# A change to a kernel

A Trainium2 kernel in Tile. Each change is traced through the code before it is run; then its result is given, and at the end why.

## The inputs

From the reference program:

~~~python
D_MODEL = 2048
BATCH = 1
SEQ = 256
DEPTH = 1
MLA_HEADS = 8
MLA_Q_RANK = 512
MLA_KV_RANK = 512
MLA_NOPE_DIM = 128
MLA_ROPE_DIM = 64
MLA_V_DIM = 128
MLA_QK_DIM = MLA_NOPE_DIM + MLA_ROPE_DIM
MLA_V_COLS = MLA_HEADS * MLA_V_DIM
ROPE_THETA = 10000.0
DIFF_HEADS = 4
DIFF_QK_DIM = 128
DIFF_V_DIM = 2 * DIFF_QK_DIM
DIFF_QK_COLS = DIFF_HEADS * 2 * DIFF_QK_DIM
DIFF_V_COLS = DIFF_HEADS * DIFF_V_DIM
D_FF = 5632
IN_SPLIT_SIZES = (MLA_Q_RANK, MLA_KV_RANK, MLA_ROPE_DIM, DIFF_QK_COLS, DIFF_QK_COLS, DIFF_V_COLS, D_MODEL, D_MODEL)
IN_COLS = sum(IN_SPLIT_SIZES)
BLOCK_Q = 128
LN_EPS = 1e-5
RMS_EPS = 1e-6
ALPHA = (2 * DEPTH) ** 0.25
BETA = (8 * DEPTH) ** -0.25
kernel_name = 'hybrid_mla_diffattn_macaron_deepnorm'
~~~

The reference program's inputs, by name, type and shape:

~~~text
x: float32 [1, 256, 2048]
positions: int32 [1, 256]
ln1_g: float32 [1, 2048]
ln1_b: float32 [1, 2048]
ffn1_w_gate: float32 [1, 2048, 5632]
ffn1_w_up: float32 [1, 2048, 5632]
ffn1_w_down: float32 [1, 5632, 2048]
w_in: float32 [1, 2048, 8256]
mla_q_norm_g: float32 [1, 512]
mla_w_uq: float32 [1, 512, 1536]
mla_kv_norm_g: float32 [1, 512]
mla_w_uk: float32 [1, 512, 1024]
mla_w_uv: float32 [1, 512, 1024]
diff_lambda_q1: float32 [1, 128]
diff_lambda_k1: float32 [1, 128]
diff_lambda_q2: float32 [1, 128]
diff_lambda_k2: float32 [1, 128]
diff_subln_g: float32 [1, 256]
w_branch_mla: float32 [1, 1024, 2048]
w_branch_diff: float32 [1, 1024, 2048]
w_out: float32 [1, 2048, 2048]
ln2_g: float32 [1, 2048]
ln2_b: float32 [1, 2048]
ffn2_w_gate: float32 [1, 2048, 5632]
ffn2_w_up: float32 [1, 2048, 5632]
ffn2_w_down: float32 [1, 5632, 2048]
ln3_g: float32 [1, 2048]
ln3_b: float32 [1, 2048]
~~~

## The kernel

This version passes the check below. Parts that the changes do not touch are left out, as marked.

~~~python
import heapq
import math
from collections import deque
from contextlib import ExitStack
import concourse.bass as bass
import concourse.tile as tile
from concourse import mybir
from concourse.masks import make_identity
from concourse._compat import with_exitstack
F32 = mybir.dt.float32
F32R = mybir.dt.float32r
I32 = mybir.dt.int32
AF = mybir.ActivationFunctionType
ALU = mybir.AluOpType
AX = mybir.AxisListType
P = 128
T = 256
D = 2048
DFF = 5632
KD = D // P
KF = DFF // P
RANK = 512
ROPE = 64
HALF = ROPE // 2
MH = 8
DH = 4
DV = 256
G = 2
SLOTS = 41
LAG = 7
RING = 10
PRIOR = 300
WARM = 16
ALPHA = 2.0 ** 0.25
LN_EPS = 1e-5
RMS_EPS = 1e-6
LAMBDA_INIT = 0.8 - 0.6 * math.exp(-0.0)
MLA_SCALE = 192 ** -0.5
DIFF_SCALE = 128 ** -0.5
SLOPES = [2.0 ** (-2.0 * (h + 1)) for h in range(DH)]
NEG = -3.0e38
MAGIC = 12582912.0
INV_2PI = 0.15915494309189535
HALF_PI = math.pi / 2.0
PI_LO = 3.1415925
def _parts_of_2pi():
    parts, rest = [6.25], 2.0 * math.pi - 6.25
    for _ in range(6):
        q = 2.0 ** (math.floor(math.log2(rest)) - 5)
        c = math.floor(rest / q) * q
        parts.append(c)
        rest -= c
    return parts
@with_exitstack
def layer_kernel(ctx: ExitStack, tc: tile.TileContext, a: dict, out: bass.AP):
    nc = tc.nc
    V, S, GP, PE = nc.vector, nc.scalar, nc.gpsimd, nc.tensor
    const = ctx.enter_context(tc.tile_pool(name="const", bufs=1))
    wpool = ctx.enter_context(tc.tile_pool(name="wpool", bufs=1))
    apool = ctx.enter_context(tc.tile_pool(name="apool", bufs=1))
    small = ctx.enter_context(tc.tile_pool(name="small", bufs=1))
    psum = ctx.enter_context(tc.tile_pool(name="psum", bufs=1, space=bass.MemoryType.PSUM))
    uid = [0]
    def nm(s):
        uid[0] += 1
        return f"{s}_{uid[0]}"
    def act_tile(shape, dt=F32, name="act"):
        return apool.tile(shape, dt, tag="act", name=nm(name), bufs=SLOTS)
    def tmp_tile(shape, name="tmp", dt=F32):
        return small.tile(shape, dt, tag="tmp", name=nm(name), bufs=6)
    def sm(n, name="sm", dt=F32):
        return small.tile([P, n], dt, tag="sm", name=nm(name), bufs=24)
    def mm_bank(name="mm"):
        return psum.tile([P, 512], F32, tag="bank", name=nm(name), bufs=8)
    def tr_bank(name="tr"):
        return mm_bank(name)
    ident = const.tile([P, P], F32, name="ident")
    make_identity(nc, ident)
    warm = tr_bank()
    mask = const.tile([P, 384], F32, name="mask")
    zero = mask[:, 0:P]
    V.memset(zero, 0.0)
    for i in range(WARM):
        PE.matmul(warm[:, 0:P], zero, zero, start=True, stop=True)
    todo = []
    step = [0]
    def later(n, fn):
        uid[0] += 1
        heapq.heappush(todo, (step[0] + n, uid[0], fn))
    def tick():
        step[0] += 1
        while todo and todo[0][0] <= step[0]:
            heapq.heappop(todo)[2]()
    def flush():
        while todo:
            heapq.heappop(todo)[2]()
    class Acts:
        def __init__(self, name, kept=()):
            self.name = name
            self.kept = kept
            self.tiles = {}
            self.ready = set()
            self.raws = {}
            self.forms = {}
        def raw(self, q):
            if q not in self.raws:
                self.raws[q] = act_tile([P, 2, 512], F32, self.name + "raw")
            return self.raws[q]
        def quad(self, q, b):
            if (q, b) not in self.tiles:
                self.tiles[q, b] = act_tile([P, 2, 4, P], F32R, self.name)
            t = self.tiles[q, b]
            return t[:, 0], t[:, 1]
        def put(self, q, b, src, i0=0, n=4):
            hi, lo = self.quad(q, b)
            hi, lo = hi[:, i0:i0 + n, :], lo[:, i0:i0 + n, :]
            if len(src.shape) == 4:
                hi, lo = (v.rearrange("p k (i c) -> p k i c", i=4) for v in (hi, lo))
            split(hi, lo, src)
            self.ready.update((4 * q + i0 + i, b) for i in range(n))
        def at(self, which, k, b):
            assert (k, b) in self.ready, (self.name, k, b)
            return self.tiles[k // 4, b][:, which, k % 4, :]
        def sevens(self, d, blocks=False):
# ... lines 125 to 127 left out
            def k_first(v):
                return v.rearrange("p (k i c) -> p k i c", k=4, i=4) if blocks else v
            def of_raw(r, b):
                return r[:, b, :].rearrange("p (i k c) -> p k i c", i=4, k=4) if blocks else r[:, b, :]
            def keep(p, hi, lo):
                at[p] = [v.rearrange("p (k t) -> p k t", k=4) for v in (hi, lo)]
            def sums():
                a0, a1, c0, c1 = (of_raw(r, b) for r in (ra, rc) for b in range(2))
                fa = st["a"] = act_tile([P, 2, 512], F32, "fa")
                fb = st["b"] = act_tile([P, 2, 512], F32, "fb")
                f5, f6, f7, f3 = (k_first(f[:, i, :]) for f in (fa, fb) for i in range(2))
                for out, in0, in1 in ((f5, a1, c1), (f7, a1, a0), (f6, a0, f5), (f3, c0, f6)):
                    V.tensor_tensor(out=out, in0=in0, in1=in1, op=ALU.subtract)
            def pair(src, p0, p1):
                hi, lo = (act_tile([P, 2, 512], F32R, "xs") for _ in range(2))
                if src is None and blocks:
                    for b in range(2):
                        split(k_first(hi[:, b, :]), k_first(lo[:, b, :]), of_raw(rc, b))
                else:
                    split(hi, lo, rc if src is None else src)
                for i, p in enumerate((p0, p1)):
                    keep(p, hi[:, i, :], lo[:, i, :])
            def minus():
                t = act_tile([P, 2, 512], F32R, "xs")
                n = tmp_tile([P, 512], "neg")
                S.mul(k_first(n), of_raw(ra, 0), -1.0)
                split(t[:, 0, :], t[:, 1, :], n)
                keep(1, t[:, 0, :], t[:, 1, :])
            return [minus, lambda: pair(None, 2, 4), sums, lambda: pair(st["a"], 5, 6), lambda: pair(st["b"], 7, 3)]
    def split(hi, lo, src):
        S.copy(hi, src)
        V.tensor_tensor(out=lo, in0=src, in1=hi.bitcast(F32), op=ALU.subtract)
# ... lines 160 to 163 left out
    def set_ring(n):
        while len(ring) > n:
            ring.pop(0)
        while len(ring) < n:
            ring.insert(0, [act_tile([P, 1024], F32R, "wring") for _ in range(2)])
    def catch_up(n):
        while len(behind) > n:
            behind.popleft()()
    def advance(n_loaded, n_prepared):
        moved = True
        while moved:
            moved = False
            if len(loaded) > n_loaded:
                prep, now, later_on = loaded.popleft()
                prep()
                prepared.append((now, later_on))
                moved = True
            if len(prepared) > n_prepared:
                now, later_on = prepared.popleft()
                now()
                behind.append(later_on or (lambda: None))
                catch_up(lag[0])
                tick()
                moved = True
    def look(n_loaded, n_prepared):
        ahead[:] = [n_loaded, n_prepared]
        advance(n_loaded, n_prepared)
    doing, making = [], []
    def unit(load, prep, now, later_on=None):
        if load is not None:
            load()
        todo_prep = [*making, prep]
        todo_now = [*doing, now]
        making.clear()
        doing.clear()
        loaded.append((lambda: [f() for f in todo_prep], lambda: [f() for f in todo_now], later_on))
        advance(*ahead)
    def next_pair():
        assert len(ring) > len(prepared) + lag[0], (len(ring), len(prepared), lag[0])
        catch_up(len(ring) - 1)
        pair = ring.pop(0)
        ring.append(pair)
        return pair
    def products(o, xs, pair, first, last):
        wh, wl = pair
        whole = [(x, wh[:, g, :]) for g, (xh, xl) in enumerate(xs) for x in (xh, xl)]
        whole += [(xh, wl[:, g, :]) for g, (xh, _) in enumerate(xs)]
        for i, (x, w) in enumerate(whole):
            PE.matmul(o, x, w, start=first and i == 0, stop=last and i == len(whole) - 1, skip_group_check=True)
    def project(w, x, k_tiles, width, done, k0=0, hook=None):
        banks = [None, None]
        units = k_tiles // G
        def half(b, j, pair):
            if j == 0:
                banks[b] = mm_bank()
            ks = [k0 + j * G + g for g in range(G)]
            products(banks[b][:, :width], [(x.at(0, k, b), x.at(1, k, b)) for k in ks], pair, j == 0, j == units - 1)
            if j == units - 1:
                done(b, banks[b])
        def one(j):
            st = {}
            def load():
                st["raw"] = wpool.tile([P, G * width], F32, tag="raw", name=nm("raw"), bufs=4)
                nc.sync.dma_start(st["raw"], w[j])
            def prep():
                pair = [t[:, :G * width] for t in next_pair()]
                split(*pair, st["raw"])
                st["pair"] = [t.rearrange("p (g n) -> p g n", g=G) for t in pair]
            return load, prep, lambda: half(0, j, st["pair"]), lambda: half(1, j, st["pair"])
# ... lines 233 to 236 left out
    PLACES = {"chain": {1: "X", 6: "X", 7: "X", 5: "Z", 2: "Y", 4: "W", 3: "Z", (0, 0): "Y", (0, 1): "W",
# ... lines 238 to 242 left out
    class Plan:
        def __init__(self):
            self.items, self.before, self.attached, self.made = [], {}, {}, {}
        def at(self, i, fn, inline=False):
            assert i >= 0, i
            (self.before if inline else self.attached).setdefault(i, []).append(fn)
        def ahead_of(self, i, fn):
            self.made.setdefault(i, []).append(fn)
        def run(self):
            for i, item in enumerate(self.items):
                for f in self.before.get(i, ()):
                    f()
                making.extend(self.made.get(i, ()))
                doing.extend(self.attached.get(i, ()))
                item()
    def one_lag():
        lag[0] = 0
        catch_up(0)
        set_ring(6)
        look(3, 4)
    class Pair:
        def __init__(self, x, ws, kind, widths=(512, 512)):
            self.x, self.w, self.kind, self.widths = x, ws, kind, widths
            self.places = PLACES[kind]
            self.banks = {}
            self.blocks = {}
            self.seen = set()
            self.k0 = 0
        def bank(self, what):
            n = self.places[what]
            first = n not in self.banks
            if first:
                self.banks[n] = mm_bank()
            return self.banks[n], first
        def seven(self, d, p, then=None):
            fresh = {1: ("A", 0, 0), 2: ("E", 0, 2), 3: ("D", 1, 2)}
            src = {1: "A", 5: "A", 6: "A", 4: "A", 2: "E", 3: "D", 7: "D"}[p]
            joins = {6: "D", 4: "E"}
            adds = {1: "A", 6: "D"}
            def one(s):
                st = {}
                def load():
                    n, n0, o = fresh[p]
                    t = self.blocks[n, s] = act_tile([P, 1024], F32, "sraw")
                    nc.sync.dma_start(t, self.w[n0][4 * d + o + s])
                def prep():
                    t = self.blocks[src, s]
                    if p in joins:
                        V.tensor_tensor(out=t, in0=t, in1=self.blocks[joins[p], s], op=ALU.add)
                    pair = next_pair()
                    split(*pair, t)
                    st["pair"] = [v.rearrange("p (g n) -> p g n", g=G) for v in pair]
                    if p in adds:
                        nc.gpsimd.dma_start(self.blocks[adds[p], s], self.w[1][4 * d + s], accum_op=ALU.add)
                def now():
                    o, first = self.bank(p)
                    xh, xl = self.x.forms[d][p]
                    products(o, [(xh[:, 2 * s + g], xl[:, 2 * s + g]) for g in range(G)], st["pair"], first, s == 1)
                    if s == 1 and then is not None:
                        then()
                unit(load if p in fresh else None, prep, now)
            return [lambda s=s: one(s) for s in range(2)]
        def plain(self, n, j, then=None, apart=False):
            return [lambda: self.plain_unit(n, j, then, apart)]
        def plain_unit(self, n, j, then, apart):
            st = {}
            width = self.widths[n]
            def load():
                st["raw"] = wpool.tile([P, G * width], F32, tag="raw", name=nm("raw"), bufs=4)
                nc.sync.dma_start(st["raw"], self.w[n][j])
            def prep():
                pair = [v[:, :G * width] for v in next_pair()]
                split(*pair, st["raw"])
                st["pair"] = [v.rearrange("p (g n) -> p g n", g=G) for v in pair]
            def half(b):
                o, first = self.bank((n, b))
                ks = [self.k0 + 2 * j + g for g in range(G)]
                products(o[:, :width], [(self.x.at(0, k, b), self.x.at(1, k, b)) for k in ks], st["pair"], first, True)
                if then is not None:
                    then(b)
            if apart:
                unit(load, prep, lambda: half(0), lambda: half(1))
            else:
                unit(load, prep, lambda: (half(0), half(1)))
    def snapshots():
        ts = [act_tile([P, 2, 512], F32, "snap") for _ in range(2)]
        return [t[:, i, :] for t in ts for i in range(2)]
    ORDER = (1, 2, None, 5, None, 3, 6, None, 4, 7, None)
    EVEN = (1, None, 2, None, 3, None, 5, None, (6, 0), None, (6, 1), None, 4, None, 7)
    def weave(order, sevens, plains):
        plains = list(plains)
        sparse = len(plains) < order.count(None)
        r, seen = [], 0
        for i in order:
            if i is None:
                seen += 1
                if not sparse or seen % 2 == 0:
                    r.append(plains.pop(0))
            elif isinstance(i, int):
                r += sevens[i]
            else:
                r.append(sevens[i[0]][i[1]])
        return r + plains
    def group(x, w0, w1, done):
        pr = Pair(x, (w0, w1), "chain")
        bk = pr.banks
        end = KD // G
        st = {}
        def snap(i, n):
            def f():
                if "t" not in st:
                    st["t"] = snapshots()
                S.copy(st["t"][i], bk[n])
            return f
        def last0(b):
            done(0, b, bk["YW"[b]], st["t"][2 * b], ALU.subtract)
        def last1(b):
            if b == 0:
                done(1, 0, bk["Z"], st["t"][1], ALU.add)
            else:
                done(1, 1, bk["X"], st["t"][3], ALU.add)
        thens = {1: snap(0, "X"), 6: snap(1, "X"), 7: snap(2, "X"), 5: snap(3, "Z")}
        sevens = {p: pr.seven(0, p, thens.get(p)) for p in range(1, 8)}
        plains = [f for n, last in enumerate((last0, last1)) for j in range(4, end)
                  for f in pr.plain(n, j, last if j == end - 1 else None)]
        return weave(ORDER, sevens, plains)
    def opening(x, ws, done, widths=(512, 512)):
        pr = Pair(x, ws, "open", widths)
        end = KD // G
        def last(n):
            return lambda b: done(n, b, pr.banks[("YW", "ZV", "XQ")[n][b]])
        return [f for q in range(KD // 4) for n in range(len(ws)) for j in (2 * q, 2 * q + 1)
                for f in pr.plain(n, j, last(n) if j == end - 1 else None, True)]
    def rows_to_quad(src, b, x, q, gain=None, shift=None):
        t = tr_bank()
        for i in range(4):
            PE.transpose(t[:, i * P:(i + 1) * P], src[:, i * P:(i + 1) * P], ident)
        if gain is not None:
            full = x.raw(q)[:, b, :] if q in x.kept else tmp_tile([P, 512], "full")
            for i in range(4):
                k = 4 * q + i
                S.activation(full[:, i * P:(i + 1) * P], t[:, i * P:(i + 1) * P], AF.Identity,
                             bias=shift[:, k:k + 1], scale=gain[:, k:k + 1])
            t = full
        x.put(q, b, t.rearrange("p (i t) -> p i t", i=4))
    def rstd(v, eps, n, between=None):
        ve = sm(n, "ve")
        V.tensor_scalar(out=ve, in0=v, scalar1=eps, scalar2=None, op0=ALU.add)
        sd = sm(n, "sd")
        S.activation(sd, ve, AF.Sqrt, scale=4.0)
        w = sm(n, "w")
        V.tensor_scalar(out=w, in0=v, scalar1=eps, scalar2=-4.0, op0=ALU.add, op1=ALU.mult)
# ... lines 395 to 399 left out
        if n == 1:
            V.scalar_tensor_tensor(out=t, in0=y, scalar=w, in1=y, op0=ALU.mult, op1=ALU.mult)
        else:
            y2 = sm(n, "y2")
            V.tensor_tensor(out=y2, in0=y, in1=y, op=ALU.mult)
# ... lines 405 to 407 left out
        return f
    def halves(residual, prior, gap, got, done=None, raw=False):
        rows = {}
        def row(i, h):
            t = rows[i, h] = act_tile([P, 1024], F32, "gb")
            nc.gpsimd.dma_start(t, prior[i][0:1, h * 1024:(h + 1) * 1024].partition_broadcast(P))
            later(6, lambda: S.mul(t, t, ALPHA))
        def fetch(b, h):
            t = act_tile([P, 1024], F32, "z")
            nc.gpsimd.dma_start(t, residual[b, :, h * 1024:(h + 1) * 1024])
            got(b, h, t)
            if raw:
                later(8, lambda: S.mul(t, t, ALPHA))
            if prior is None:
                return
            for i, op in ((0, ALU.mult), (1, ALU.add)):
                later(7 + i, lambda i=i, op=op: V.tensor_tensor(out=t, in0=t, in1=rows[i, h], op=op))
            if done is not None:
                later(9, lambda: done(b, h, t))
        n = 0
        for h in range(2):
            jobs = [] if prior is None else [lambda i=i, h=h: row(i, h) for i in range(2)]
            for f in jobs + [lambda b=b, h=h: fetch(b, h) for b in range(2)]:
                later(n, f)
                n += gap
    def polish(res, prior):
        def back(b, h, t):
            nc.gpsimd.dma_start(res[b, :, h * 1024:(h + 1) * 1024], t)
        halves(res, prior, 12, lambda b, h, t: None, back)
    class LayerNorm:
        def __init__(self, scale, residual, last, each, x=None, cols=None, prior=None, raw=False):
# ... lines 439 to 441 left out
            if cols is not None:
                self.cols = [small.tile([P, KD], F32, tag="cols", name=nm("cols"), bufs=4) for _ in range(2)]
# ... lines 444 to 446 left out
            self.z = [[None, None], [None, None]]
            def got(b, h, t):
                self.z[b][h] = t
            halves(residual, prior, 8 if prior is None else 3, got, raw=raw)
            self.rows = last
            self.gb = None
            self.stats = [small.tile([P, 4, 6], F32, tag="bn", name=nm("bn"), bufs=4) for _ in range(2)]
        def take_row(self, i, h):
            if self.gb is None:
                self.gb = [[None, None], [None, None]]
            t = self.gb[i][h] = act_tile([P, 1024], F32, "gb")
            nc.gpsimd.dma_start(t, self.rows[i][0:1, h * 1024:(h + 1) * 1024].partition_broadcast(P))
        def at(self, c, b):
            return self.z[b][c // 2][:, (c % 2) * 512:(c % 2) * 512 + 512]
        def join(self, c, b, src, sign):
            z = self.at(c, b)
            V.scalar_tensor_tensor(out=z, in0=src, scalar=sign * self.scale, in1=z, op0=ALU.mult, op1=ALU.add)
        def evac(self, c, b, bank):
            z = self.at(c, b)
            with tc.high_priority(offset=PRIOR):
                if self.scale == 1.0:
                    V.tensor_tensor(out=z, in0=bank, in1=z, op=ALU.add)
                else:
                    V.scalar_tensor_tensor(out=z, in0=bank, scalar=self.scale, in1=z,
                                           op0=ALU.mult, op1=ALU.add)
# ... lines 472 to 484 left out
                def center(c):
                    V.scalar_tensor_tensor(out=zs[c], in0=zs[c], scalar=mv[:, 0:1], in1=gs[c],
                                           op0=ALU.subtract, op1=ALU.mult)
# ... lines 488 to 500 left out
        def turn(self, b):
            def one(c):
                rows_to_quad(self.at(c, b), b, self.x, c, *self.cols)
            if b == 0:
                for c in range(4):
                    catch_up(3 - c)
                    one(c)
                lag[0] = 0
            else:
                for c in range(4):
                    later(4 + c, lambda c=c: one(c))
                lag[0] = LAG
    def ffn(n, x, wgu, wdn, residual, rows, each, first=None, nxt=None, cols=None, prior=None):
        hb = {}
        hT = dram.tile([KF // 4, 2, P, 512], F32, name=f"hT{n}")
        def put_h(b, q):
            t = tmp_tile([P, 512], "blocks")
            V.transpose(t, hb[b, q])
            for i in range(4):
                nc.gpsimd.dma_start(hT[q, b].rearrange("(g r) (i f) -> i r g f", g=4, i=4)[i],
                                    t[32 * i:32 * (i + 1), :].rearrange("r (g f) -> r g f", g=4))
        def half(c, b, up, gate):
            q = c // 2
            sg = tmp_tile([P, 256], "sg")
            S.activation(sg, gate, AF.Silu)
            if c % 2 == 0:
                hb[b, q] = tmp_tile([P, 512], "hb")
            o = (c % 2) * 256
            V.tensor_tensor(out=hb[b, q][:, o:o + 256], in0=up, in1=sg, op=ALU.mult)
            if c % 2 == 1:
                later(2, lambda: put_h(b, q))
        def gu_done(c, b, bank):
            half(c, b, bank[:, 256:512], bank[:, 0:256])
        def sum_done(c, b, bank, snap, op):
            t = tmp_tile([P, 512], "gus")
            V.tensor_tensor(out=t, in0=bank, in1=snap, op=op)
            half(c, b, t[:, 256:512], t[:, 0:256])
        plan = Plan()
        items, at, ahead_of = plan.items, plan.at, plan.ahead_of
        items += opening(x, (wgu[0], wgu[1]), gu_done)
        for p in range(1, KF // 4):
            items += group(x, wgu[2 * p], wgu[2 * p + 1],
                           lambda n_, b, bank, snap, op, p=p: sum_done(2 * p + n_, b, bank, snap, op))
        for i, f in enumerate(x.sevens(0)):
            (ahead_of if first is not None else at)(i + 10, f)
        if first is not None:
            first(at, ahead_of)
        if prior is not None:
            at(KD + 22, lambda: polish(residual, prior))
        at(16, one_lag)
        hx = [Acts("h") for _ in range(2)]
        st = {}
        def get(i, q):
            nc.scalar.dma_start(hx[i].raw(q), hT[q].rearrange("b p f -> p b f"))
        def put(i, q, b):
            hx[i].put(q, b, hx[i].raw(q)[:, b, :].rearrange("p (i k c) -> p k i c", i=4, k=4))
        def take(i, q):
            at(len(items) - 16, lambda: get(i, q))
            for b in range(2):
                at(len(items) - 4 + b, lambda b=b: put(i, q, b))
        for i, (c0, c1) in enumerate(((0, 1), (2, 3))):
            pr = Pair(hx[i], (wdn[c0], wdn[c1]), "stream")
            bk = pr.banks
            sums = {}
            def gather(p, i=i, c0=c0, c1=c1, bk=bk, sums=sums):
                ln = st["ln"]
                if p == 1:
                    sums["t"] = snapshots()
                s1, s2, s3, q5 = sums["t"]
                def more(n, out, bank, src, c, b, sign):
                    def f():
                        if bank is not None:
                            V.tensor_tensor(out=out, in0=bk[bank], in1=src, op=ALU.add)
                        ln.join(c, b, out, sign)
                    later(n, f)
                if p == 1:
                    S.copy(s1, bk["U1"])
                    more(1, s1, None, None, c0, 0, -1.0)
                if p == 6:
                    V.tensor_tensor(out=s2, in0=bk["U6"], in1=s1, op=ALU.add)
                if p == 7:
                    more(1, s3, "U7", s2, c0, 1, -1.0)
                    more(3, s2, "Q", s2, c1, 0, 1.0)
                    more(5, s3, "Q", s3, c1, 1, 1.0)
            def ends(n, i=i, c0=c0, c1=c1, bk=bk):
                names = (("Y", "W"), ("Z", "V"))[n]
                return lambda b: st["ln"].evac((c0, c1)[n], b, bk[names[b]])
            def lone(q, ns=(0, 0, 1, 1), apart=False, i=i, pr=pr):
                if (q, 0) not in pr.seen:
                    pr.seen.add((q, 0))
                    take(i, q)
                js = {0: [2 * q, 2 * q + 1], 1: [2 * q, 2 * q + 1]}
                r = []
                for n in ns:
                    j = js[n].pop(0)
                    r += pr.plain(n, j, ends(n) if j == KF // G - 1 else None, apart)
                return r
            def seven(d, qs, last, i=i, pr=pr, gather=gather):
                t = len(items)
                at(t - 18, lambda: get(i, 2 * d))
                at(t - 16, lambda: get(i, 2 * d + 1))
                for k, f in enumerate(hx_forms(i, d)):
                    at(t - 7 + k, f)
                for m, q in enumerate(qs):
                    at(t - 12 + 12 * m, lambda q=q: get(i, q))
                    for b in range(2):
                        at(t - 1 + b + 11 * m, lambda q=q, b=b: put(i, q, b))
                plains = [f for q in qs for n in range(2) for g in range(2) for f in pr.plain(n, 2 * q + g)]
                sevens = {p: pr.seven(d, p, (lambda p=p: gather(p)) if last else None) for p in range(1, 8)}
                return weave(EVEN, sevens, plains)
            def hx_forms(i, d):
                box = []
                def step(k):
                    if not box:
                        box.extend(hx[i].sevens(d, True))
                    box[k]()
                return [lambda k=k: step(k) for k in range(5)]
            if i == 0:
                at(len(items) + 2, lambda: st.update(ln=LayerNorm(0.5, residual, rows, each, nxt, cols, None, prior is None)))
            items += lone(4)
            items += seven(0, (5, 6), False)
            items += lone(7)
            if i == 0:
                items += seven(1, (8, 9), True)
                if n == 1:
                    at(len(items) - 10, setup)
                    for k in range(3):
                        at(len(items) + (0, 3, 5)[k], lambda k=k: todo_setup[k]())
                items += lone(10)
            else:
                items += seven(1, (8,), True)
                if rows is not None:
                    for k in range(4):
                        at(len(items) - 6 + 2 * k, lambda k=k: st["ln"].take_row(k % 2, k // 2))
                at(len(items), widen, True)
                for m in range(2):
                    for q in (9, 10):
                        items += lone(q, (m, m), True)
        plan.run()
    def at_unit(u, fn):
        def hook(j):
            if j == u:
                fn()
        return hook
    def widen():
        look(3, 2)
        set_ring(RING)
        lag[0] = LAG
    bias = [const.tile([P, 384], F32, name=f"bias{h}") for h in range(DH)]
    sincos = const.tile([P, 2, 2, HALF], F32, name="sincos")
    lam = const.tile([P, 1], F32, name="lam")
    subg = const.tile([P, DV], F32, name="subg")
    def setup():
        GP.memset(mask, 0.0)
        for o in (0, 256):
            GP.affine_select(out=mask[:, o:o + P], in_=mask[:, o:o + P], pattern=[[-1, P]],
                             compare_op=ALU.is_ge, fill=NEG, base=0, channel_multiplier=1)
        pos_i = sm(2, "pos_i", I32)
        nc.gpsimd.dma_start(pos_i, a["pos_col"])
        row_i = tmp_tile([P, T], "row_i", I32)
        nc.gpsimd.dma_start(row_i, a["pos_row"].partition_broadcast(P))
        invf = tmp_tile([P, HALF], "invf")
        nc.gpsimd.dma_start(invf, a["inv_freq"].partition_broadcast(P))
        lv = tmp_tile([P, 4, P], "lv")
        nc.gpsimd.dma_start(lv.rearrange("p a n -> p (a n)"), a["lam"].partition_broadcast(P))
        nc.gpsimd.dma_start(subg, a["subln_g"].partition_broadcast(P))
        todo_setup[:] = [lambda: angles(pos_i, invf), lambda: masks(pos_i, row_i), lambda: lambdas(lv)]
# ... lines 668 to 701 left out
    def lambdas(lv):
        lp = tmp_tile([P, 2, P], "lp")
        V.tensor_tensor(out=lp, in0=lv[:, 0:2, :], in1=lv[:, 2:4, :], op=ALU.mult)
        ls = sm(2, "ls")
        V.tensor_reduce(out=ls, in_=lp, axis=AX.X, op=ALU.add)
        le = sm(2, "le")
        S.activation(le, ls, AF.Exp)
        ld = sm(1, "ld")
        V.tensor_tensor(out=ld, in0=le[:, 0:1], in1=le[:, 1:2], op=ALU.subtract)
        V.tensor_scalar(out=lam, in0=ld, scalar1=LAMBDA_INIT, scalar2=None, op0=ALU.add)
        V.tensor_scalar(out=subg, in0=subg, scalar1=1.0 - LAMBDA_INIT, scalar2=None, op0=ALU.mult)
    def rope(dst1, dst2, src, b, heads):
        v = src.rearrange("p (h j i) -> p h j i", h=heads, j=2)
        n = heads * ROPE
        tc_ = tmp_tile([P, heads, 2, HALF], "ropec")
        ts_ = tmp_tile([P, heads, 2, HALF], "ropes")
        sin = sincos[:, b, 0, :].unsqueeze(1).unsqueeze(1).to_broadcast([P, heads, 2, HALF])
        cos = sincos[:, b, 1, :].unsqueeze(1).unsqueeze(1).to_broadcast([P, heads, 2, HALF])
        V.tensor_tensor(out=tc_, in0=v, in1=cos, op=ALU.mult)
        V.tensor_tensor(out=ts_, in0=v, in1=sin, op=ALU.mult)
        V.tensor_tensor(out=dst1, in0=tc_[:, :, 0, :], in1=ts_[:, :, 1, :], op=ALU.subtract)
        V.tensor_tensor(out=dst2, in0=ts_[:, :, 0, :], in1=tc_[:, :, 1, :], op=ALU.add)
    def to_cols(row, dst, b, n):
        t = tr_bank()
        for i in range(n):
            PE.transpose(t[:, i * P:(i + 1) * P], row[:, i * P:(i + 1) * P], ident)
        S.copy(dst[:, 0:n, b * P:(b + 1) * P], t[:, :n * P].rearrange("p (i t) -> p i t", i=n))
    def softmax(s, scale, bias_t):
        t = tmp_tile([P, 384], "st")
        V.scalar_tensor_tensor(out=t, in0=s[:, 0:384], scalar=scale, in1=bias_t, op0=ALU.mult, op1=ALU.add)
        mx = sm(2, "mx")
        V.tensor_reduce(out=mx[:, 0:1], in_=t[:, 0:P], axis=AX.X, op=ALU.max)
        V.tensor_reduce(out=mx[:, 1:2], in_=t[:, P:384], axis=AX.X, op=ALU.max)
        nmx = sm(2, "nmx")
        V.tensor_scalar(out=nmx, in0=mx, scalar1=-1.0, scalar2=None, op0=ALU.mult)
        p = small.tile([P, 384], F32, tag="p", name=nm("p"), bufs=3)
        sums = sm(2, "sums")
        S.activation(p[:, 0:P], t[:, 0:P], AF.Exp, bias=nmx[:, 0:1], accum_out=sums[:, 0:1])
        S.activation(p[:, P:384], t[:, P:384], AF.Exp, bias=nmx[:, 1:2], accum_out=sums[:, 1:2])
        r = sm(2, "rs")
        V.reciprocal(r, sums)
        return p, r
    SEG = ((0, P), (P, 384))
    def p_cols(p):
        t = tr_bank()
        for i in range(3):
            PE.transpose(t[:, i * P:(i + 1) * P], p[:, i * P:(i + 1) * P], ident)
        pt = small.tile([P, 384], F32, tag="p", name=nm("pt"), bufs=3)
        S.copy(pt, t[:, 0:384])
        return pt
    def mixer(x, norm):
        c_row = [act_tile([P, 1024], F32, "c_row") for _ in range(2)]
        gain = act_tile([P, 1024], F32, "gain")
        nc.gpsimd.dma_start(gain, a["c_gain"].partition_broadcast(P))
        cn = Acts("cn")
        krT = act_tile([P, 2, T], F32, "krT")
        plan = Plan()
        items, at = plan.items, plan.at
        def c_norm(b, i):
            c = c_row[b][:, i * RANK:(i + 1) * RANK]
            junk = tmp_tile([P, RANK], "junk")
            ss = sm(1, "ss")
            S.activation(junk, c, AF.Square, accum_out=ss)
            ms = sm(1, "ms")
            V.tensor_scalar(out=ms, in0=ss, scalar1=1.0 / RANK, scalar2=None, op0=ALU.mult)
            r = rstd(ms, RMS_EPS, 1)
            V.scalar_tensor_tensor(out=c, in0=c, scalar=r, in1=gain[:, i * RANK:(i + 1) * RANK],
                                   op0=ALU.mult, op1=ALU.mult)
            later(4, lambda: rows_to_quad(c, b, cn, i))
        def c_done(n, b, bank):
            lo, hi = ((0, 512), (512, 800), (800, 1024))[n]
            S.copy(c_row[b][:, lo:hi], bank[:, 0:hi - lo])
            if n == 0:
                later(1 + 2 * b, lambda: c_norm(b, 0))
            if n == 2:
                kr_done(b, bank[:, hi - lo:hi - lo + ROPE])
                later(1 + 2 * b, lambda: c_norm(b, 1))
        def kr_done(b, bank):
            kr = tmp_tile([P, T], "kr_row")
            V.memset(kr[:, 64:192], 0.0)
            rope(kr[:, 0:32].unsqueeze(1), kr[:, 32:64].unsqueeze(1), bank, b, 1)
            V.tensor_copy(kr[:, 192:256], kr[:, 0:64])
            later(3, lambda: to_cols(kr, krT, b, 2))
        def parks(n, name):
            return [dram.tile([2, P, 512], F32, name=f"{name}{c}") for c in range(n)]
        def park_cols(t, dst):
            tr = tr_bank()
            for i in range(4):
                PE.transpose(tr[:, i * P:(i + 1) * P], t[:, i * P:(i + 1) * P], ident)
            u = tmp_tile([P, 512], "turned")
            S.copy(u, tr)
            nc.gpsimd.dma_start(dst, u)
        def fetch_cols(park):
            t = act_tile([P, 4, T], F32, "cols4")
            for b in range(2):
                nc.scalar.dma_start(t[:, :, b * P:(b + 1) * P], park[b].rearrange("p (k t) -> p k t", k=4))
            return t
        def fetch_rows(park):
            t = act_tile([P, 2, 512], F32, "rows4")
            nc.scalar.dma_start(t, park.rearrange("b p f -> p b f"))
            return t
        def summed(park, as_cols):
            def done(n, b, bank, snap, op):
                t = tmp_tile([P, 512], "sum")
                V.tensor_tensor(out=t, in0=bank, in1=snap, op=op)
                if as_cols:
                    later(2, lambda: park_cols(t, park[n][b]))
                else:
                    nc.gpsimd.dma_start(park[n][b], t)
            return done
        def short(ws, k0, finish):
            pr = Pair(cn, ws, "open")
            pr.k0 = k0
            def last(n):
                def f(b):
                    finish(n, b, pr.banks[("YW", "ZV")[n][b]])
                return f
            for j in range(2):
                for n in range(2):
                    if ws[n] is not None:
                        items.extend(pr.plain(n, j, last(n) if j == 1 else None))
        def copied(park, as_cols):
            def finish(n, b, bank):
                t = tmp_tile([P, 512], "copy")
                S.copy(t, bank)
                if as_cols:
                    later(2, lambda: park_cols(t, park[n][b]))
                else:
                    nc.gpsimd.dma_start(park[n][b], t)
            return finish
        qp, kp, vp, dqp, dkp, dvp = (parks(2, n) for n in ("q", "k", "v", "dq", "dk", "dv"))
        qrp = parks(1, "qr")[0]
        omp, odp = parks(2, "om"), parks(2, "od")
        gp = [parks(2, f"gate{f}_") for f in range(4)]
        def qr_finish(n, b, bank):
            t = tmp_tile([P, 512], "qr")
            tv = t.rearrange("p (h j i) -> p h j i", h=MH, j=2)
            rope(tv[:, :, 0, :], tv[:, :, 1, :], bank, b, MH)
            later(3, lambda: park_cols(t, qrp[b]))
        items += opening(x, [a[f"wc{n}"][0] for n in range(3)], c_done, (512, 288, 288))
        for i, f in enumerate(x.sevens(0)):
            at(i + 17, f)
        at(len(items), one_lag)
        items += group(x, a["wdq"][0], a["wdq"][1], summed(dqp, True))
        short((a["wuq"][0], a["wuq"][1]), 0, copied(qp, True))
        short((a["wuq"][2], None), 0, qr_finish)
        short((a["wuk"][0], a["wuk"][1]), 4, copied(kp, True))
        short((a["wuv"][0], a["wuv"][1]), 4, copied(vp, False))
        t_mla = len(items)
        items += group(x, a["wdk"][0], a["wdk"][1], summed(dkp, True))
        items += group(x, a["wdv"][0], a["wdv"][1], summed(dvp, False))
        t_diff = len(items)
        for f in range(4):
            items += group(x, a["wgm"][f], a["wgd"][f], summed(gp[f], False))
        om = Acts("om")
        od = Acts("od")
        sets = {}
        def mla_head(h):
            st = {}
            def scores():
                s = tr_bank()
                for b, (lo, hi) in enumerate(SEG):
                    n = hi - lo
                    qT, kT, _ = sets["mla", h // 4]
                    PE.matmul(s[:, lo:hi], qT[:, h % 4, b * P:(b + 1) * P], kT[:, h % 4, 0:n],
                              start=True, stop=False)
                    PE.matmul(s[:, lo:hi], sets["qr"][:, h // 2, b * P:(b + 1) * P], krT[:, h % 2, 0:n],
                              start=False, stop=True)
                p, r = softmax(s, MLA_SCALE, mask)
                for b, (lo, hi) in enumerate(SEG):
                    V.tensor_scalar(out=p[:, lo:hi], in0=p[:, lo:hi], scalar1=r[:, b:b + 1], scalar2=None,
                                    op0=ALU.mult)
                st["p"] = p
            def turn():
                st["pt"] = p_cols(st["p"])
            def values():
                pt = st["pt"]
                o = tr_bank()
                v = [sets["mla", h // 4][2][:, b, (h % 4) * P:(h % 4 + 1) * P] for b in range(2)]
                PE.matmul(o[:, 0:T], v[0], pt[:, 0:T], start=True, stop=False)
                PE.matmul(o[:, P:T], v[1], pt[:, T:384], start=False, stop=True)
                u = tmp_tile([P, T], "omu")
                S.copy(u, o[:, 0:T])
                nc.gpsimd.dma_start(omp[h // 4][:, :, (h % 4) * P:(h % 4 + 1) * P].rearrange("b p t -> p b t"),
                                    u.rearrange("p (b t) -> p b t", b=2))
            return scores, turn, values
        def diff_head(h):
            st = {}
            def scores():
                pr = []
                for m in range(2):
                    s = tr_bank()
                    i = 2 * h + m
                    for b, (lo, hi) in enumerate(SEG):
                        dqT, dkT, _ = sets["diff", i // 4]
                        PE.matmul(s[:, lo:hi], dqT[:, i % 4, b * P:(b + 1) * P],
                                  dkT[:, i % 4, 0:hi - lo], start=True, stop=True)
                    pr.append(softmax(s, DIFF_SCALE, bias[h]))
                (p1, r1), (p2, r2) = pr
                rl = sm(2, "rl")
                V.tensor_scalar(out=rl, in0=r2, scalar1=lam, scalar2=None, op0=ALU.mult)
                for b, (lo, hi) in enumerate(SEG):
                    V.tensor_scalar(out=p2[:, lo:hi], in0=p2[:, lo:hi], scalar1=rl[:, b:b + 1], scalar2=None,
                                    op0=ALU.mult)
                    V.scalar_tensor_tensor(out=p1[:, lo:hi], in0=p1[:, lo:hi], scalar=r1[:, b:b + 1],
                                           in1=p2[:, lo:hi], op0=ALU.mult, op1=ALU.subtract)
                st["p"] = p1
            def turn():
                st["pt"] = p_cols(st["p"])
            def values():
                pt = st["pt"]
                o = tr_bank()
                dvh = [sets["diff", h // 2][2][:, b, (h % 2) * DV:(h % 2 + 1) * DV] for b in range(2)]
                PE.matmul(o[:, 0:DV], pt[:, 0:P], dvh[0], start=True, stop=True)
                PE.matmul(o[:, DV:2 * DV], pt[:, P:T], dvh[0], start=True, stop=False)
                PE.matmul(o[:, DV:2 * DV], pt[:, T:384], dvh[1], start=False, stop=True)
                ss = sm(2, "oss")
                junk = tmp_tile([P, 512], "junk")
                for b in range(2):
                    S.activation(junk[:, b * DV:(b + 1) * DV], o[:, b * DV:(b + 1) * DV], AF.Square,
                                 accum_out=ss[:, b:b + 1])
                ms = sm(2, "oms")
                V.tensor_scalar(out=ms, in0=ss, scalar1=1.0 / DV, scalar2=None, op0=ALU.mult)
                r = rstd(ms, RMS_EPS, 2)
                orow = tmp_tile([P, 512], "orow")
                for b in range(2):
                    V.scalar_tensor_tensor(out=orow[:, b * DV:(b + 1) * DV], in0=o[:, b * DV:(b + 1) * DV],
                                           scalar=r[:, b:b + 1], in1=subg, op0=ALU.mult, op1=ALU.mult)
                st["o"] = orow
            def turn2():
                t = tr_bank()
                for i in range(4):
                    PE.transpose(t[:, i * P:(i + 1) * P], st["o"][:, i * P:(i + 1) * P], ident)
                u = tmp_tile([P, 512], "odu")
                S.copy(u, t)
                nc.gpsimd.dma_start(odp[h // 2][:, :, (h % 2) * 256:(h % 2 + 1) * 256].rearrange("b p t -> p b t"),
                                    u.rearrange("p (b t) -> p b t", b=2))
            return scores, turn, values, turn2
        def take(kind, c):
            q, k, v = (qp, kp, vp) if kind == "mla" else (dqp, dkp, dvp)
            sets[kind, c] = (fetch_cols(q[c]), fetch_cols(k[c]), fetch_rows(v[c]))
        at(t_mla + 7, lambda: sets.update(qr=fetch_cols(qrp)))
        for c in range(2):
            at(t_mla + 8 + 22 * c, lambda c=c: take("mla", c))
            at(t_diff + 10 + 20 * c, lambda c=c: take("diff", c))
        for h in range(MH):
            for i, f in enumerate(mla_head(h)):
                at(t_mla + 18 + 6 * h + (0, 5, 9)[i], f)
        for h in range(DH):
            for i, f in enumerate(diff_head(h)):
                at(t_diff + 24 + 10 * h + (0, 7, 11, 16)[i], f)
        def back(x_, park, q, i):
            st = {}
            at(i, lambda: st.update(t=fetch_rows(park[q])))
            for b in range(2):
                at(i + 8 + b, lambda b=b: x_.put(q, b, st["t"][:, b, :].rearrange("p (k t) -> p k t", k=4)))
        end = len(items)
        back(om, omp, 0, end - 44)
        back(om, omp, 1, end - 37)
        back(od, odp, 0, end - 28)
        back(od, odp, 1, end - 12)
        gates = {}
        def gate(f):
            for i in range(2):
                gate_half(f, i)
        def gate_half(f, i):
            gates[f, i] = fetch_rows(gp[f][i])
        at(end - 16, lambda: gate_half(0, 0), True)
        at(end - 8, lambda: gate_half(0, 1), True)
        plan.run()
        yq = Acts("y")
        def branch(f):
            g0, g1 = gates[f, 0], gates[f, 1]
            def done0(b, bank):
                V.tensor_tensor(out=g0[:, b, :], in0=bank, in1=g0[:, b, :], op=ALU.mult)
            def done1(b, bank):
                V.tensor_tensor(out=g1[:, b, :], in0=bank, in1=g1[:, b, :], op=ALU.mult)
                V.tensor_tensor(out=g0[:, b, :], in0=g0[:, b, :], in1=g1[:, b, :], op=ALU.add)
                later(5, lambda: rows_to_quad(g0[:, b, :], b, yq, f))
            def open_gates():
                for t in (g0, g1):
                    S.activation(t, t, AF.Sigmoid)
            project(a["wbm"][f], om, MH, 512, done0, hook=at_unit(2, lambda: making.append(open_gates)))
            project(a["wbd"][f], od, MH, 512, done1)
        for f in range(4):
            if f < 3:
                gate(f + 1)
            if f == 1:
                ln = norm()
            branch(f)
        return yq, ln
    dram = ctx.enter_context(tc.tile_pool(name="dram", bufs=1, space=bass.MemoryType.DRAM))
    res = [dram.tile([2, P, D], F32, name=f"res{i}") for i in range(2)]
    xq = Acts("x", (0, 1))
    def first(at, ahead_of):
        for i, q, b in ((0, 0, 0), (1, 0, 1), (3, 1, 0), (4, 1, 1), (6, 2, 0), (7, 2, 1), (9, 3, 0), (10, 3, 1)):
            raw = xq.raw(q)[:, b, :]
            at(i, lambda raw=raw, q=q, b=b: nc.sync.dma_start(raw, a["xT"][q, b]), True)
            ahead_of(4 * q + b, lambda raw=raw, q=q, b=b: xq.put(q, b, raw.rearrange("p (k t) -> p k t", k=4)))
    set_ring(RING)
    look(3, 4)
    lag[0] = 1
    def keep(i):
        def each(b, c, z):
            nc.gpsimd.dma_start(res[i][b, :, c * 512:(c + 1) * 512], z)
        return each
    h1 = Acts("h1", (0, 1))
    ffn(1, xq, a["gu1"], a["dn1"], a["x"], None, keep(0), first, h1, (a["ln1_gc"], a["ln1_bc"]))
    h2 = Acts("h2", (0, 1))
    yq, ln = mixer(h1, lambda: LayerNorm(1.0, res[0], None, keep(1), h2, (a["ln2_gc"], a["ln2_bc"]),
                                         (a["ln1_g"], a["ln1_b"])))
    for c in range(4):
        project(a["w_out"][c], yq, KD, 512, lambda b, bank, c=c: ln.evac(c, b, bank),
                hook=at_unit(0, widen) if c == 3 else None)
    ffn(2, h2, a["gu2"], a["dn2"], res[1], (a["ln3_g"], a["ln3_b"]),
        lambda b, c, z: nc.sync.dma_start(out[b * P:(b + 1) * P, c * 512:(c + 1) * 512], z),
# ... lines 1018 to 1021 left out
def _chunks(w, width):
    k, n = w.shape
    return w.reshape(k // (G * P), G, P, n // width, width).transpose(3, 0, 2, 1, 4).reshape(
        n // width, k // (G * P), P, G * width)
# ... lines 1026 to 1068 left out
def _build(arrays):
    import numpy as np
    import concourse.bacc as bacc
    nc = bacc.Bacc("TRN2", target_bir_lowering=False, num_devices=1)
    aps = {k: nc.dram_tensor(f"in_{k}_dram", v.shape, mybir.dt.from_np(v.dtype), kind="ExternalInput").ap()
           for k, v in arrays.items()}
    out = nc.dram_tensor("out_0_dram", (T, D), F32, kind="ExternalOutput").ap()
    with tile.TileContext(nc) as tc:
        layer_kernel(tc, aps, out)
    return nc
def kernel(**inputs):
    from concourse.bass_utils import run_bass_kernel_spmd
    arrays = _layout(inputs)
    nc = _build(arrays)
    r = run_bass_kernel_spmd(nc, [{f"in_{k}_dram": v for k, v in arrays.items()}], core_ids=[0])
    return r.results[0]["out_0_dram"].reshape(1, T, D)
~~~

## The check

Each version is built for the chip and then run in the instruction-level simulator with its race detector on. The run must end, and the outputs must be finite and agree with the reference within bounds. A version can fail by a data race, a semaphore race, a deadlock, NaN or inf, wrong values, a read of memory that it has not written, or a refusal by the build. The simulator fills memory that was never written with NaN and refuses most reads of bytes that still belong to an earlier tile. Tile gives a tile its slot at its first write; tiles of one tag take their slots in the order in which the code first writes them, while other ready work may be reordered; a deadlock over slots is found when the kernel is built.

## Change 1, to the kernel above

~~~diff
--- before.py
+++ after.py
@@ -26,7 +26,7 @@
 DH = 4
 DV = 256
 G = 2
-SLOTS = 41
+SLOTS = 42
 LAG = 7
 RING = 10
 PRIOR = 300
@@ -327,7 +327,7 @@
     def snapshots():
         ts = [act_tile([P, 2, 512], F32, "snap") for _ in range(2)]
         return [t[:, i, :] for t in ts for i in range(2)]
-    ORDER = (1, 2, None, 5, None, 3, 6, None, 4, 7, None)
+    ORDER = (1, None, 2, None, 5, 3, 6, None, 4, None, 7)
     EVEN = (1, None, 2, None, 3, None, 5, None, (6, 0), None, (6, 1), None, 4, None, 7)
     def weave(order, sevens, plains):
         plains = list(plains)
~~~

### Trace

1. Hunk 1: `SLOTS` goes from 41 to 42. It is the `bufs` of tag "act" in `apool`, so it touches only the SBUF size of that pool. Hunk 2: `ORDER` goes from `(1, 2, None, 5, None, 3, 6, None, 4, 7, None)` to `(1, None, 2, None, 5, 3, 6, None, 4, None, 7)`. It touches `group` alone: the plain units' positions, hence banks X, Y, Z, W and the snapshots in `st["t"]`. `EVEN` is unchanged.

2. Size of one "act" slot. `[P, 2, 512]` F32, `[P, 2, 4, P]` F32R, `[P, 1024]` and `[P, 4, T]` all take 1024 × 4 = 4096 bytes per partition. The tag grows from 41 × 4096 = 167936 to 42 × 4096 = 172032 bytes.

3. Does the rest leave room? The other printed tags, in bytes per partition:
   - `raw`: `[P, G * width]` with width 512 is 4096, × 4 = 16384.
   - `tmp`: largest is `[P, 512]` F32, 2048, × 6 = 12288. `[P, 8, 2, 32]` in `rope` is also 2048.
   - `p`: 384 × 4 = 1536, × 3 = 4608.
   - const: ident 512, mask 1536, four biases 6144, sincos 2·2·32·4 = 512, subg 1024, lam 4 (32 if padded): 9732 to 9760.
   - `cols`: 64 × 4 = 256. `bn`: 96 × 4 = 384. `sm`: 24 slots, 768 at 32 bytes each.

4. Sum without "act": 16384 + 12288 + 4608 + 9760 + 256 + 384 + 768 = 44448. With 41 slots it is 212384. With 42 slots it is 216480. The Trainium skill's SBUF page gives 224 KiB active per partition less 16 KiB of DMA-descriptor scratch, about 208 KiB, or 212992 bytes. The old total is under by 608 bytes; the new one is over by 3488.

5. Could the small tags be overcounted enough to matter? Dropping `sm`, `cols`, `bn` and all padding leaves 172032 + 16384 + 12288 + 4608 + 9732 = 215044, still more than 2,000 over. Left-out lines could only add tiles to this. The four pools are all entered on `ctx` for the whole kernel, so none reuses another's space. The scratch cannot be assumed away, since the kernel issues many `nc.gpsimd.dma_start`, whose descriptor rings live in that carveout. The extra slot does not fit.

6. Hunk 2 now. Sevens keep the sequence 1, 2, 5, 3, 6, 4, 7, so the weight blocks A, D and E go through the same joins and accumulating DMAs in the same sequence. That part of the weight combination is untouched.

7. Plains in `group`: n = 0 with j = 4..7, then n = 1 with j = 4..7, eight in all. `order.count(None)` is 4 in both versions, so `sparse` is False and each None pops one plain.
   Before: 1, 2, (0,4), 5, (0,5), 3, 6, (0,6), 4, 7, (0,7), then n = 1.
   After: 1, (0,4), 2, (0,5), 5, 3, 6, (0,6), 4, (0,7), 7, then n = 1.

8. Who reads what at (0,7)? It carries `last0`, which calls `done(0, b, bk["YW"[b]], st["t"][2 * b], ALU.subtract)`. For b = 0 it reads `t[0]`, written by `snap(0, "X")` after product 1: present. For b = 1 it reads `t[2]`, written only by `7: snap(2, "X")`. Product 7 now follows (0,7), so the subtraction is issued before the copy that fills `t[2]`.

9. Does anything else write `t[2]` first? `snapshots()` makes two tiles; `t[2]` and `t[3]` are the halves of the second. Product 5 fills `t[3]` through `snap(3, "Z")`, giving the tile its slot, while the `t[2]` half stays unwritten or holds an earlier tile's bytes. Tile derives its dependencies from traced order, so it will not move the read behind the later copy. The first group of `ffn`, p = 1, would already meet this as a G fault, if the kernel reached simulation.

10. Early banks: (0,4) may open Y or W before product 2 or 4. `bank` computes `first` by bank name, so whichever comes first starts the bank. The rest of `PLACES` is left out; the printed entries show nothing wrong here.

11. Weighing: two faults stand. The snapshot read is certain on any schedule but appears only at run time. The space overflow of at least 2052 bytes per partition is met earlier, at allocation in the build. The forecast is a build refusal for lack of SBUF space, with the unwritten snapshot read as the next candidate should the space limit be looser than stated.

Verdict before the run: the build refuses it (chance of passing: 2 in 100).

### Result

The version was refused by the build.

~~~text
ValueError: Not enough space for pool "small" with 17.875 kb per partition, max_allocated=0 in MemoryType.SB. There was 14.3125 kb per partition left
  Pool allocated at kernel.py:61
  line 1082, in kernel: nc = _build(arrays)
  line 1077, in _build: layer_kernel(tc, aps, out)
~~~

## Trying a fix

Step 5 found it: pool "small" asks for 17.875 kb, 14.3125 kb remain, and the shortage of 3.5625 kb is less than the 4 kb slot added by `SLOTS = 42`. Steps 8 and 9 found the hidden second fault, mended by putting product 7 before the fourth `None`.

~~~diff
--- before.py
+++ after.py
@@ -27,5 +27,5 @@
 DV = 256
 G = 2
-SLOTS = 42
+SLOTS = 41
 LAG = 7
 RING = 10
@@ -328,5 +328,5 @@
         ts = [act_tile([P, 2, 512], F32, "snap") for _ in range(2)]
         return [t[:, i, :] for t in ts for i in range(2)]
-    ORDER = (1, None, 2, None, 5, 3, 6, None, 4, None, 7)
+    ORDER = (1, None, 2, None, 5, 3, 6, None, 4, 7, None)
     EVEN = (1, None, 2, None, 3, None, 5, None, (6, 0), None, (6, 1), None, 4, None, 7)
     def weave(order, sevens, plains):
~~~

With 41 slots the pool "small" has 18.3125 kb for its 17.875 kb, leaving 0.4375 kb. Snapshot `t[2]` is now filled by product 7 before `last0` reads it. Banks still open as X, Y, W, Z, unit counts stay equal, and E is loaded one unit later than in the passing version, with D unmoved. The remaining risk is a slot deadlock from the shifted first writes, which looks small because no block is held longer. Chance of passing: 90 in 100.

The patched version passed the check.

The run confirms that the patched version builds and passes; it was not run on a chip. The patch cures the fault for the check, but gives up the 42nd slot and the plain unit between products 4 and 7. Two moves in `ORDER` stay: the first plain unit goes ahead of product 2 and the second ahead of product 5. The third `None` follows product 6 in every version. Cutting `raw` from 4 to 3 `bufs` would free 4096 bytes, enough for the slot, untried. The `ORDER` of the change was not tested with 41 slots, so no run proves that mending it was needed.

## Why change 1 failed

The rule that decides the case, stated by the message, is that pools open together must fit in the SBUF of a partition; the Trainium skill's SBUF page puts that at about 208 KiB usable. `const`, `wpool` and `apool` are entered before `small`, so `small` is the pool refused. Before the change, 448 spare bytes protected these lines.

The second fault rests on the code alone. A snapshot half must be written before a plain unit's `last0` reads it. The kernel above kept this by placing product 7 before the last None of `ORDER`, as the patched version does.

On a chip. The build refuses this version, so no program exists and nothing reaches a chip.

The trace in hindsight. Steps 2, 3 and 5 decided it, above all the lower bound in step 5: 215044 bytes against about 208 KiB, over by more than 2,000, which recounts correctly. Step 1 is too narrow where it says that `SLOTS` touches only the SBUF size of the pool: it also sets how many "act" tiles can hold a slot at once, though that did not decide the case. Step 4 is false in two numbers. "under by 608 bytes" should be 448, and "over by 3488" should be 3648, by the message. The 160 bytes between lie outside `small`, whose tiles recount exactly to the size in the message with `sm` padded to 32 bytes a slot. They are in left-out lines, in padding or in a slightly lower limit, and the message does not say which. Step 4 took its limit from an approximate figure on the SBUF page. Steps 7 to 9 recount correctly from the code, but no run reached the order they describe, since the patched version mends it together with the slot count. Step 10 rests on the printed entries of `PLACES`, which settle Y and W; the rest of `PLACES` is left out, and the pass agrees with it for the patched order.

To carry over. When a change raises the `bufs` of a tag with 4096-byte slots in a nearly full SBUF, add every open pool in bytes and compare the spare room with one slot; here 448 bytes remained.
